# A change to a kernel

A Trainium2 kernel in Tile. Each change is traced through the code before it is run; then its result is given, and at the end why.

## The reference

~~~python
import jax, jax.numpy as jnp
from jax import lax
import numpy as np
D_MODEL = 1024
BATCH = 1
SEQ = 2048
DEPTH = 1
N_MIXERS = 4
EXPAND = 2
EXP_WIDTH = EXPAND * D_MODEL
CHUNK = 128
GM_HEADS = 8
GM_HEAD_DIM = EXP_WIDTH // GM_HEADS
CONV_WIDTH = 31
SHORT_CONV_WIDTH = 3
POOL_WINDOWS = (2, 4, 8, 16)
POOL_GROUP = EXP_WIDTH // len(POOL_WINDOWS)
EPS = 1e-6
N_GM = (DEPTH + 3) // N_MIXERS
N_CV = (DEPTH + 2) // N_MIXERS
N_SC = (DEPTH + 1) // N_MIXERS
N_PL = DEPTH // N_MIXERS
kernel_name = "hybrid_interleaved_conv_pool_gmlp_encoder"
def rmsnorm(x, g):
    xf = x.astype(jnp.float32)
    y = xf * lax.rsqrt(jnp.mean(xf * xf, axis=-1, keepdims=True) + EPS)
    return y.astype(x.dtype) * g
def layernorm(x, g, b):
    xf = x.astype(jnp.float32)
    mu = jnp.mean(xf, axis=-1, keepdims=True)
    xc = xf - mu
    y = xc * lax.rsqrt(jnp.mean(xc * xc, axis=-1, keepdims=True) + EPS)
    return y.astype(x.dtype) * g + b
def depthwise_conv(x, w, pad):
    return lax.conv_general_dilated(
        x, w[:, None, :], window_strides=(1,), padding=[(pad, pad)],
        dimension_numbers=("NWC", "WIO", "NWC"), feature_group_count=x.shape[-1])
def chunked_gmlp(h, w_in, ln_g, ln_b, sp_w, sp_b, w_out):
    bsz, seq, _ = h.shape
    u, v, z = jnp.split(h @ w_in, 3, axis=-1)
    u = jax.nn.gelu(u)
    v = layernorm(jax.nn.gelu(v), ln_g, ln_b)
    v = v.reshape(bsz, seq // CHUNK, CHUNK, GM_HEADS, GM_HEAD_DIM)
    v = jnp.einsum("hpq,bnqhc->bnphc", sp_w, v) + sp_b.T[None, None, :, :, None]
    v = v.reshape(bsz, seq, EXP_WIDTH)
    return (u * v * jax.nn.silu(z)) @ w_out
def conformer_conv(h, w_in, dw_w, dw_b, ln_g, ln_b, w_out):
    a, g, z = jnp.split(h @ w_in, 3, axis=-1)
    y = a * jax.nn.sigmoid(g)
    y = depthwise_conv(y, dw_w, CONV_WIDTH // 2) + dw_b
    y = jax.nn.silu(layernorm(y, ln_g, ln_b))
    return (y * jax.nn.silu(z)) @ w_out
def short_gated_conv(h, w_in, conv_w, w_out):
    bg, cg, v, z = jnp.split(h @ w_in, 4, axis=-1)
    y = bg * depthwise_conv(cg * v, conv_w, SHORT_CONV_WIDTH // 2)
    return (y * jax.nn.silu(z)) @ w_out
def multiscale_pool(h, w_in, pool_w, pool_b, scale, w_out):
    p, z = jnp.split(h @ w_in, 2, axis=-1)
    bsz, seq, _ = p.shape
    pf = p.astype(jnp.float32)
    cs = jnp.concatenate([jnp.zeros((bsz, 1, EXP_WIDTH), jnp.float32),
                          jnp.cumsum(pf, axis=1)], axis=1)
    t = jnp.arange(seq)
    outs = []
    for gi, w in enumerate(POOL_WINDOWS):
        sl = slice(gi * POOL_GROUP, (gi + 1) * POOL_GROUP)
        lo = jnp.clip(t - w // 2, 0, seq - 1)
        hi = jnp.clip(t + w - 1 - w // 2, 0, seq - 1)
        csg = cs[..., sl]
        win_sum = jnp.take(csg, hi + 1, axis=1) - jnp.take(csg, lo, axis=1)
        mean = win_sum / (hi - lo + 1).astype(jnp.float32)[None, :, None]
        d = (mean - pf[..., sl]).astype(p.dtype)
        outs.append(d @ pool_w[gi] + pool_b[gi])
    y = jnp.concatenate(outs, axis=-1) * scale
    return (y * jax.nn.silu(z)) @ w_out
def setup_inputs(seed: int = 0) -> dict:
    key = jax.random.key(seed)
    ks = iter(jax.random.split(key, 40))
    nrm = lambda shape, s: jax.random.normal(next(ks), shape, jnp.float32) * s
    D, E = D_MODEL, EXP_WIDTH
    return {
        "x": nrm((BATCH, SEQ, D), 1.0),
        "c": nrm((BATCH, D), 1.0),
        "norm_g": 1.0 + nrm((DEPTH, D), 0.02),
        "ada_w": nrm((DEPTH, D, 3 * D), 0.5 * D ** -0.5),
        "ada_b": nrm((DEPTH, 3 * D), 0.02),
        "gm_w_in": nrm((N_GM, D, 3 * E), D ** -0.5),
        "gm_ln_g": 1.0 + nrm((N_GM, E), 0.02),
        "gm_ln_b": nrm((N_GM, E), 0.02),
        "gm_sp_w": nrm((N_GM, GM_HEADS, CHUNK, CHUNK), CHUNK ** -0.5),
        "gm_sp_b": 1.0 + nrm((N_GM, GM_HEADS, CHUNK), 0.02),
        "gm_w_out": nrm((N_GM, E, D), E ** -0.5),
        "cv_w_in": nrm((N_CV, D, 3 * E), D ** -0.5),
        "cv_dw_w": nrm((N_CV, CONV_WIDTH, E), CONV_WIDTH ** -0.5),
        "cv_dw_b": nrm((N_CV, E), 0.02),
        "cv_ln_g": 1.0 + nrm((N_CV, E), 0.02),
        "cv_ln_b": nrm((N_CV, E), 0.02),
        "cv_w_out": nrm((N_CV, E, D), E ** -0.5),
        "sc_w_in": nrm((N_SC, D, 4 * E), D ** -0.5),
        "sc_conv_w": nrm((N_SC, SHORT_CONV_WIDTH, E), SHORT_CONV_WIDTH ** -0.5),
        "sc_w_out": nrm((N_SC, E, D), E ** -0.5),
        "pl_w_in": nrm((N_PL, D, 2 * E), D ** -0.5),
        "pl_w": nrm((N_PL, len(POOL_WINDOWS), POOL_GROUP, POOL_GROUP), POOL_GROUP ** -0.5),
        "pl_b": nrm((N_PL, len(POOL_WINDOWS), POOL_GROUP), 0.02),
        "pl_scale": 1.0 + nrm((N_PL, E), 0.1),
        "pl_w_out": nrm((N_PL, E, D), E ** -0.5),
        "final_g": 1.0 + nrm((D,), 0.02),
    }
def reference(x, c, norm_g, ada_w, ada_b,
              gm_w_in, gm_ln_g, gm_ln_b, gm_sp_w, gm_sp_b, gm_w_out,
              cv_w_in, cv_dw_w, cv_dw_b, cv_ln_g, cv_ln_b, cv_w_out,
              sc_w_in, sc_conv_w, sc_w_out,
              pl_w_in, pl_w, pl_b, pl_scale, pl_w_out,
              final_g):
    c_act = jax.nn.silu(c)
    for i in range(DEPTH):
        kind, j = i % N_MIXERS, i // N_MIXERS
        mod = c_act @ ada_w[i] + ada_b[i]
        shift, scale, gate = jnp.split(mod, 3, axis=-1)
        h = rmsnorm(x, norm_g[i]) * (1.0 + scale[:, None, :]) + shift[:, None, :]
        if kind == 0:
            y = chunked_gmlp(h, gm_w_in[j], gm_ln_g[j], gm_ln_b[j],
                             gm_sp_w[j], gm_sp_b[j], gm_w_out[j])
        elif kind == 1:
            y = conformer_conv(h, cv_w_in[j], cv_dw_w[j], cv_dw_b[j],
                               cv_ln_g[j], cv_ln_b[j], cv_w_out[j])
        elif kind == 2:
            y = short_gated_conv(h, sc_w_in[j], sc_conv_w[j], sc_w_out[j])
        else:
            y = multiscale_pool(h, pl_w_in[j], pl_w[j], pl_b[j], pl_scale[j], pl_w_out[j])
        x = x + gate[:, None, :] * y
    return rmsnorm(x, final_g)
_first_inputs = setup_inputs
def setup_inputs(seed=0):
    import zlib
    import numpy as np
    out = dict(_first_inputs(seed))
    spreads = {}
    factors = {'norm_g': 8.0,
     'ada_b': 3.457,
     'gm_ln_g': 8.0,
     'gm_ln_b': 8.0,
     'gm_sp_b': 8.0,
     'final_g': 2.807}
    for name, (base, spread) in spreads.items():
        noise = np.random.default_rng([zlib.crc32(name.encode()), seed]).standard_normal(out[name].shape)
        drawn = base * np.exp(spread * noise) if base else spread * noise
        out[name] = __import__('jax').numpy.asarray(drawn.astype(out[name].dtype))
    for name, factor in factors.items():
        out[name] = (out[name] * factor).astype(out[name].dtype)
    return out
_narrow_inputs = setup_inputs
def setup_inputs(seed=0):
    out = dict(_narrow_inputs(seed))
    wider = {'gm_ln_g': 4.5, 'gm_ln_b': 4.44, 'gm_sp_b': 4.64, 'final_g': 3.28}
    for name, times in wider.items():
        mean = out[name].mean()
        out[name] = (mean + times * (out[name] - mean)).astype(out[name].dtype)
    return out
_drawn_inputs = setup_inputs
def setup_inputs(seed=0):
    import zlib
    import numpy as np
    out = dict(_drawn_inputs(seed))
    spreads = {}
    factors = {}
    for name, (base, spread) in spreads.items():
        noise = np.random.default_rng([zlib.crc32(name.encode()), seed]).standard_normal(out[name].shape)
        drawn = base * np.exp(spread * noise) if base else spread * noise
        out[name] = __import__('jax').numpy.asarray(drawn.astype(out[name].dtype))
    for name, factor in factors.items():
        out[name] = (out[name] * factor).astype(out[name].dtype)
    return out
~~~

## The kernel

This version passes the check below.

~~~python
from contextlib import ExitStack
import concourse.bass as bass
import concourse.tile as tile
from concourse import mybir
from concourse.masks import make_identity
from concourse._compat import with_exitstack
F32 = mybir.dt.float32
F32R = mybir.dt.float32r
BF16 = mybir.dt.bfloat16
AF = mybir.ActivationFunctionType
ALU = mybir.AluOpType
PSUM = bass.MemoryType.PSUM
DRAM = bass.MemoryType.DRAM
P = 128
EPS = 1e-6
@with_exitstack
def kernel_body(
    ctx: ExitStack,
    tc: tile.TileContext,
    x: bass.AP,
    c: bass.AP,
    norm_g: bass.AP,
    ada_w: bass.AP,
    ada_b: bass.AP,
    w_in: bass.AP,
    ln_g: bass.AP,
    ln_b: bass.AP,
    sp_w: bass.AP,
    sp_b: bass.AP,
    w_out: bass.AP,
    final_g: bass.AP,
    out: bass.AP,
):
    nc = tc.nc
    T, D = x.shape
    E = w_out.shape[0]
    H = sp_w.shape[0]
    NB = 2
    TB = T // NB
    HT = TB // 2
    NCH = TB // P
    KD = D // P
    KH = KD // 2
    KE = E // P
    FU = E // H
    FB = 512
    NDB = D // FB
    const = ctx.enter_context(tc.tile_pool(name="const", bufs=1))
    spool = ctx.enter_context(tc.tile_pool(name="spool", bufs=1))
    wraw = ctx.enter_context(tc.tile_pool(name="wraw", bufs=2))
    whp = ctx.enter_context(tc.tile_pool(name="whp", bufs=4))
    wlp = ctx.enter_context(tc.tile_pool(name="wlp", bufs=4))
    cp = ctx.enter_context(tc.tile_pool(name="cp", bufs=15))
    small = ctx.enter_context(tc.tile_pool(name="small", bufs=2))
    acc = ctx.enter_context(tc.tile_pool(name="acc", bufs=6, space=PSUM))
    aux = ctx.enter_context(tc.tile_pool(name="aux", bufs=2, space=PSUM))
    dram = ctx.enter_context(tc.tile_pool(name="dram", bufs=1, space=DRAM))
    def acc_bank(name):
        return acc.tile([P, 512], F32, tag="acc", name=name)
    def aux_bank(name):
        return aux.tile([P, 512], F32, tag="aux", name=name)
    v_dram = [dram.tile([P, NCH, FU], F32, name=f"v_dram{j}") for j in range(H)]
    g_dram = [[dram.tile([P, TB], F32, name=f"g_dram{b}_{e}") for e in range(KE)] for b in range(NB)]
    h_dram = [dram.tile([P, TB], F32, name=f"h_dram{k}") for k in range(KD)]
    gate_dram = dram.tile([1, D], F32, name="gate_dram")
    addt_dram = dram.tile([P, KE, P], F32, name="addt_dram")
    ident = const.tile([P, P], F32, name="ident")
    make_identity(nc, ident)
    ones = const.tile([P, P], F32, name="ones")
    nc.vector.memset(ones, 1.0)
    mhalf = const.tile([P, NCH], F32, name="mhalf")
    nc.vector.memset(mhalf, -0.5)
    mscale = const.tile([P, KD], F32, name="mscale")
    mshift = const.tile([P, KD], F32, name="mshift")
    c_act = const.tile([P, KD], F32, name="c_act")
    lncols = const.tile([P, 2 * KE], F32, name="lncols")
    R_LG, R_LB = 0, KE
    spT = const.tile([P, H, P], F32, name="spT")
    wq = {
        "v": w_in[:, E:2 * E].rearrange("(k p) f -> p k f", p=P),
        "u": w_in[:, 0:E].rearrange("(k p) f -> p k f", p=P),
        "z": w_in[:, 2 * E:3 * E].rearrange("(k p) f -> p k f", p=P),
    }
    ada_v = ada_w.rearrange("(k p) n -> p k n", p=P)
    def rstd_of(ss, n, name):
        r = small.tile([P, n], F32, tag="rstd", name=name)
        m = small.tile([P, n], F32, tag="rstd_in", name=name + "_m")
        nc.vector.tensor_scalar(m, ss, 1.0 / D, EPS, op0=ALU.mult, op1=ALU.add)
        nc.gpsimd.tensor_tensor(r, m, mhalf[:, :n], op=ALU.pow)
        return r
    def normalize_x(xt, name, on_act=False):
        sq = c_tile(f"sq_{name}", (P, D), BF16)
        ss = small.tile([P, 1], F32, tag="ss", name=f"ss_{name}")
        nc.scalar.activation(sq, xt, AF.Square, accum_out=ss)
        r = rstd_of(ss, 1, f"r_{name}")
        if on_act:
            nc.scalar.activation(xt, xt, AF.Copy, scale=r)
        else:
            nc.vector.tensor_scalar(xt, xt, r, None, op0=ALU.mult)
    def split(hi, lo, src):
        nc.scalar.activation(hi, src, AF.Copy)
        nc.vector.tensor_tensor(lo, src, hi.bitcast(F32), op=ALU.subtract)
    def split_w(src, name, shape=(P, KH, P)):
        hi = whp.tile(list(shape), F32R, tag="hi", name=f"hi_{name}")
        lo = wlp.tile(list(shape), F32R, tag="lo", name=f"lo_{name}")
        split(hi, lo, src)
        return hi, lo
    def mm3(ps, sh, sl, mh, ml, first, last):
        nc.tensor.matmul(ps, lhsT=sh, rhs=mh, start=first, stop=False)
        nc.tensor.matmul(ps, lhsT=sh, rhs=ml, start=False, stop=False)
        nc.tensor.matmul(ps, lhsT=sl, rhs=mh, start=False, stop=last)
    def c_tile(name, shape=(P, HT), dt=F32):
        return cp.tile(list(shape), dt, tag="c", name=name)
    A11, A12, A22, S1, S2, S3, S4 = range(7)
    S = [[None] * KH for _ in range(7)]
    def s_slot(i, k, part, dt, name, shape=(P, HT)):
        return spool.tile(list(shape), dt, tag=f"s{part}{i}_{k}", name=name)
    def put(b, i, k, src):
        hi = s_slot(i, k, "h", F32R, f"sh_{b}_{i}_{k}")
        lo = s_slot(i, k, "l", F32R, f"sl_{b}_{i}_{k}")
        split(hi, lo, src)
        S[i][k] = (hi, lo)
    def comb(b, i, k, p, q, op, t=None):
        if t is None:
            t = c_tile(f"st_{b}_{i}_{k}")
        nc.vector.tensor_tensor(t, p, q, op=op)
        put(b, i, k, t)
        return t
    R_C, R_G, R_SH, R_SC, NR = 0, KD, 2 * KD, 3 * KD, 4 * KD
    NF = 6
    def mod_load(pool, j):
        if j % 3 == 2:
            aw = pool.tile([P, 2, KD, P], F32, tag="aw", name=f"aw_{j}")
        else:
            aw = wraw.tile([P, 2, KD, P], F32, tag="raw", name=f"aw_{j}")
        for s in range(2):
            nc.sync.dma_start(aw[:, s], ada_v[:, :, s * D + j * P:s * D + (j + 1) * P])
        return aw
    def mod_sum(j, aw):
        am = s_slot(A22, j % KH, "hl"[j // KH], F32, f"am_{j}", (P, 2, 2, P))
        for k in range(KD):
            a, ck = am[:, k % 2], c_act[:, k:k + 1]
            if k < 2:
                nc.scalar.activation(a, aw[:, :, k, :], AF.Copy, scale=ck)
            else:
                nc.vector.scalar_tensor_tensor(a, aw[:, :, k, :], ck, a, op0=ALU.mult, op1=ALU.add)
            if k == 3:
                yield None
        nc.vector.tensor_tensor(am[:, 0], am[:, 0], am[:, 1], op=ALU.add)
        pm = aux_bank(f"pm_{j}")
        for s in (1, 0):
            nc.tensor.matmul(
                pm[:, s:s + 1], lhsT=am[:, 0, s, :], rhs=ones[:, 0:1], start=True, stop=True
            )
        yield pm
    def mod_cols(cols, j, pm):
        nc.vector.tensor_tensor(
            mscale[:, j:j + 1], pm[:, 1:2], cols[:, R_SC + j:R_SC + j + 1], op=ALU.add
        )
        nc.vector.tensor_scalar(
            mscale[:, j:j + 1], mscale[:, j:j + 1], 1.0, cols[:, R_G + j:R_G + j + 1],
            op0=ALU.add, op1=ALU.mult,
        )
        nc.vector.tensor_tensor(
            mshift[:, j:j + 1], pm[:, 0:1], cols[:, R_SH + j:R_SH + j + 1], op=ALU.add
        )
    def modulate(out, src, k):
        nc.scalar.activation(
            out, src, AF.Identity, bias=mshift[:, k:k + 1], scale=mscale[:, k:k + 1]
        )
    def load_half(pool, m):
        tiles = []
        for ch in range(HT // P):
            xt = pool.tile([P, D], F32, tag="x", name=f"x_{m}_{ch}", bufs=4)
            t0 = m * HT + ch * P
            nc.sync.dma_start(xt, x[t0:t0 + P, :])
            tiles.append(xt)
        return tiles
    def transpose_half(tiles, m, k, bank):
        ps = bank(f"psx_{m}_{k}")
        for ch, xt in enumerate(tiles):
            nc.tensor.transpose(ps[:, ch * P:(ch + 1) * P], xt[:, k * P:(k + 1) * P], ident)
        return ps
    def first_load(k):
        src = w_in[k * P:(k + 1) * P, E:E + NF * FU].rearrange("p (j f) -> p j f", f=FU)
        pieces = []
        for i, (j0, j1) in enumerate(((0, 4), (4, NF))):
            raw = s_slot(S1 if k < KH else S2, k % KH, "hl"[i], F32, f"wf_{k}_{i}", (P, j1 - j0, P))
            nc.sync.dma_start(raw, src[:, j0:j1, 0:P])
            pieces.append(raw)
        return pieces
    def first_split(k, pieces):
        ws = []
        for i, raw in enumerate(pieces):
            n = raw.shape[1]
            hi = whp.tile([P, n, P], F32R, tag="hi", name=f"hi_wf_{k}_{i}")
            lo = wlp.tile([P, n, P], F32R, tag="lo", name=f"lo_wf_{k}_{i}")
            nc.scalar.activation(hi, raw, AF.Copy)
            nc.vector.tensor_tensor(lo, raw, hi.bitcast(F32), op=ALU.subtract)
            ws += [(hi[:, j, :], lo[:, j, :]) for j in range(n)]
        return ws
    class Unit:
        def __init__(self, b, kind, j):
            self.b, self.kind, self.j = b, kind, j
            self.name = f"{b}_{kind}_{j}"
            self.c1 = self.c11 = self.c12 = self.u2 = self.raw = None
            self.eng = nc.gpsimd if kind == "v" else nc.vector
            self.func = AF.Silu if kind == "z" else AF.Gelu_apprx_tanh
        def load(self):
            raw = wraw.tile([P, KD, FU], F32, tag="raw", name=f"raw_{self.name}")
            nc.sync.dma_start(raw, wq[self.kind][:, :, self.j * FU:(self.j + 1) * FU])
            self.raw = raw
            self.b11, self.b12 = raw[:, 0:KH, 0:P], raw[:, 0:KH, P:FU]
            self.b21, self.b22 = raw[:, KH:KD, 0:P], raw[:, KH:KD, P:FU]
        def prod(self, i, w, name):
            hi, lo = w
            ps = acc_bank(f"{name}_{self.name}")
            for k in range(KH):
                mm3(ps, hi[:, k, :], lo[:, k, :], *S[i][k], k == 0, k == KH - 1)
            return ps
        def tile(self, name):
            return c_tile(f"{name}_{self.name}")
        def finish(self, t):
            nc.scalar.activation(t, t, self.func)
        def add(self, ps, t, out=None):
            nc.vector.tensor_tensor(t if out is None else out, ps, t, op=ALU.add)
        def p1(self, ps=None):
            if ps is None:
                w = split_w(self.b11, f"b11_{self.name}")
                ps = self.prod(A11, w, "p1")
            self.c1 = self.tile("c1")
            nc.scalar.activation(self.c1, ps, AF.Copy)
        def t1(self):
            self.eng.tensor_tensor(self.b11, self.b12, self.b11, op=ALU.subtract)
        def p5(self):
            n = self.name
            w = split_w(self.b11, f"t1_{n}")
            nc.vector.tensor_tensor(self.b11, self.b22, self.b11, op=ALU.subtract)
            self.ps5 = self.prod(S1, w, "p5")
        def p6(self):
            n = self.name
            w = split_w(self.b11, f"t2_{n}")
            nc.vector.tensor_tensor(self.b11, self.b21, self.b11, op=ALU.subtract)
            self.eng.tensor_tensor(self.b12, self.b22, self.b12, op=ALU.subtract)
            ps = self.prod(S2, w, "p6")
            if self.c11 is None:
                self.u2 = self.tile("u2")
            else:
                self.u2 = self.c1
            self.u4 = self.tile("u4")
            self.add(ps, self.c1, self.u2)
            self.add(self.ps5, self.u2, self.u4)
        def p3(self):
            w = split_w(self.b22, f"b22_{self.name}")
            ps = self.prod(S4, w, "p3")
            self.c12 = self.tile("c12")
            self.add(ps, self.u4, self.c12)
            self.finish(self.c12)
        def p7(self):
            w = split_w(self.b12, f"t3_{self.name}")
            ps = self.prod(S3, w, "p7")
            self.c22 = self.tile("c22") if self.c12 is None else self.u4
            self.add(ps, self.u4, self.c22)
            self.finish(self.c22)
            self.add(ps, self.u2)
        def p4(self):
            w = split_w(self.b11, f"t4_{self.name}")
            ps = self.prod(A22, w, "p4")
            self.add(ps, self.u2)
            self.finish(self.u2)
        def p2(self, ps=None, tile=None):
            if ps is None:
                w = split_w(self.b21, f"b21_{self.name}")
                ps = self.prod(A12, w, "p2")
            if tile is not None:
                self.c11 = tile
            else:
                self.c11 = self.tile("c11") if self.u2 is None else self.c1
            self.add(ps, self.c1, self.c11)
            self.finish(self.c11)
        def parts(self):
            return {(0, 0): self.c11, (0, 1): self.c12, (1, 0): self.u2, (1, 1): self.c22}
    def after_v(u, m, f, ct, stats):
        n = f"{u.name}_{m}_{f}"
        ps = aux_bank(f"psv_{n}")
        for i in range(HT // P):
            nc.tensor.transpose(ps[:, i * P:(i + 1) * P], ct[:, i * P:(i + 1) * P], ident)
        vt = c_tile(f"vt_{n}", (P, HT // P, P))
        nc.scalar.activation(vt, ps.rearrange("p (i f) -> p i f", f=P), AF.Copy)
        c0 = m * (HT // P)
        for i in range(HT // P):
            nc.vector.bn_stats(stats[:, c0 + i, 2 * u.j + f, :], vt[:, i, :])
        nc.sync.dma_start(
            v_dram[u.j][:, c0:c0 + HT // P, f * P:(f + 1) * P], vt
        )
    def load_v(b, j, mv, lr):
        vt = vp.tile([P, NCH, FU], F32, tag="v", name=f"vn_{b}_{j}")
        nc.sync.dma_start(vt, v_dram[j])
        for ch in range(NCH):
            nc.vector.tensor_scalar(
                vt[:, ch, :], vt[:, ch, :], mv[:, ch, 0:1], lr[:, ch:ch + 1],
                op0=ALU.subtract, op1=ALU.mult,
            )
        at = vp.tile([P, 2, P], F32, tag="at", name=f"at_{b}_{j}")
        nc.sync.dma_start(at, addt_dram[:, 2 * j:2 * j + 2, :])
        return vt, at
    def after_u(u, m, f, vt, at):
        cb = 2 * u.j + f
        n = f"{u.name}_{m}_{f}"
        pm = aux_bank(f"pmix_{n}")
        for i in range(NCH // 2):
            nc.tensor.matmul(
                pm[:, i * P:(i + 1) * P],
                lhsT=vt[:, m * (NCH // 2) + i, f * P:(f + 1) * P], rhs=spT[:, u.j, :],
                start=True, stop=True,
            )
        t = c_tile(f"t_{n}", (P, NCH // 2, P))
        nc.vector.scalar_tensor_tensor(
            t, pm.rearrange("p (n t) -> p n t", t=P), lncols[:, R_LG + cb:R_LG + cb + 1],
            at[:, f:f + 1, :].broadcast_to([P, NCH // 2, P]), op0=ALU.mult, op1=ALU.add,
        )
        ct = u.parts()[m, f]
        nc.vector.tensor_tensor(ct, ct, t.rearrange("p n t -> p (n t)"), op=ALU.mult)
    def after_z(u, uu, m, f):
        ct = u.parts()[m, f]
        nc.vector.tensor_tensor(ct, uu.parts()[m, f], ct, op=ALU.mult)
        nc.sync.dma_start(g_dram[u.b][2 * u.j + f][:, m * HT:(m + 1) * HT], ct)
    def prepare_ln():
        lrows = c_tile("lrows", (P, P))
        nc.sync.dma_start(lrows[0:KE, :], ln_g.rearrange("o (k p) -> (o k) p", p=P))
        nc.sync.dma_start(lrows[KE:2 * KE, :], ln_b.rearrange("o (k p) -> (o k) p", p=P))
        ps = aux_bank("ps_lrows")
        nc.tensor.transpose(ps[:, :2 * KE], lrows[:2 * KE, :], ident[:2 * KE, :2 * KE])
        nc.vector.tensor_copy(lncols, ps[:, :2 * KE])
    def prepare_spatial(g):
        sp_sb = c_tile(f"sp_sb_{g}", (P, 4, P))
        nc.sync.dma_start(sp_sb, sp_w[4 * g:4 * g + 4].rearrange("h p q -> p h q"))
        spb = c_tile(f"spb_{g}", (P, 4, P))
        nc.sync.dma_start(
            spb,
            sp_b[4 * g:4 * g + 4].rearrange("(o h) p -> o h p", o=1).broadcast_to([P, 4, P]),
        )
        ps = aux_bank(f"ps_sp_{g}")
        for i in range(4):
            nc.tensor.transpose(ps[:, i * P:(i + 1) * P], sp_sb[:, i, :], ident)
        nc.vector.tensor_copy(
            spT[:, 4 * g:4 * g + 4, :], ps.rearrange("p (h q) -> p h q", q=P)
        )
        ps = aux_bank(f"ps_rs_{g}")
        nc.tensor.matmul(ps, lhsT=ones, rhs=spT[:, 4 * g:4 * g + 4, :], start=True, stop=True)
        at = vp.tile([P, 4, 2, P], F32, tag="v", name=f"addt_{g}")
        for i in range(4):
            for f in range(2):
                cb = (4 * g + i) * 2 + f
                nc.vector.scalar_tensor_tensor(
                    at[:, i, f, :], ps[:, i * P:(i + 1) * P],
                    lncols[:, R_LB + cb:R_LB + cb + 1], spb[:, i, :],
                    op0=ALU.mult, op1=ALU.add,
                )
        nc.sync.dma_start(
            addt_dram[:, 8 * g:8 * g + 8, :], at.rearrange("p h f q -> p (h f) q")
        )
    def prepare_gate(n, gate_sum):
        k, db = divmod(n, NDB)
        sl = slice(db * FB, (db + 1) * FB)
        gw = c_tile(f"gw_{n}", (P, FB))
        nc.sync.dma_start(gw, ada_v[:, k, 2 * D + db * FB:2 * D + (db + 1) * FB])
        ck = c_act[:, k:k + 1]
        if k == 0:
            nc.vector.tensor_scalar(gate_sum[:, sl], gw, ck, None, op0=ALU.mult)
        else:
            nc.vector.scalar_tensor_tensor(
                gate_sum[:, sl], gw, ck, gate_sum[:, sl], op0=ALU.mult, op1=ALU.add
            )
    def finish_gate(gate_sum):
        for b in range(NDB):
            ps = aux_bank(f"ps_gate_{b}")
            sl = slice(b * FB, (b + 1) * FB)
            grow = c_tile(f"grow_{b}")
            nc.sync.dma_start(grow[0:1, :], ada_b[:, 2 * D + b * FB:2 * D + (b + 1) * FB])
            nc.tensor.matmul(ps, lhsT=ones, rhs=gate_sum[:, sl], start=True, stop=True)
            nc.vector.tensor_tensor(grow[0:1, :], ps[0:1, :], grow[0:1, :], op=ALU.add)
            nc.sync.dma_start(gate_dram[:, sl], grow[0:1, :])
    def prepare_h(tp):
        xt = vp.tile([P, 2, D], F32, tag="v", name=f"x_1_{tp}")
        t0 = TB + tp * 2 * P
        nc.sync.dma_start(xt, x[t0:t0 + 2 * P, :].rearrange("(i p) d -> p i d", p=P))
        for i in range(2):
            normalize_x(xt[:, i, :], f"1_{tp}_{i}", True)
        for k2 in range(KD // 2):
            ps = aux_bank(f"psh_{tp}_{k2}")
            ht = c_tile(f"ht_{tp}_{k2}", (P, 2, 2 * P))
            for kk in range(2):
                k = 2 * k2 + kk
                for i in range(2):
                    nc.tensor.transpose(
                        ps[:, (2 * kk + i) * P:(2 * kk + i + 1) * P],
                        xt[:, i, k * P:(k + 1) * P], ident,
                    )
            for kk in range(2):
                k = 2 * k2 + kk
                modulate(ht[:, kk, :], ps[:, 2 * kk * P:2 * (kk + 1) * P], k)
                nc.sync.dma_start(h_dram[k][:, tp * 2 * P:(tp + 1) * 2 * P], ht[:, kk, :])
    NT = 6
    def out_load(b, n):
        q, e = divmod(n, KE)
        if e % 2 == 0:
            pair = wraw.tile([P, 2, D], F32, tag="raw", name=f"wr_{b}_{n}")
            nc.sync.dma_start(
                pair, w_out[e * P:(e + 2) * P, :].rearrange("(i p) d -> p i d", p=P)
            )
            out_pairs[0] = pair
        gr = c_tile(f"gr_{b}_{n}")
        nc.sync.dma_start(gr, g_dram[b][e][:, q * HT:(q + 1) * HT])
        return out_pairs[0][:, e % 2, :], gr
    out_pairs = [None]
    def out_split(b, n, raw, held=None):
        wr, gr = raw
        name = f"{b}_{n}"
        if held is None:
            gh, gl = c_tile(f"gh_{name}", dt=F32R), c_tile(f"gl_{name}", dt=F32R)
            split(gh, gl, gr)
            ws = [
                split_w(wr[:, db * FB:(db + 1) * FB], f"o{db}_{name}", (P, FB))
                for db in range(NDB)
            ]
            return gh, gl, ws
        t = []
        for m in range(held * 6, held * 6 + 6):
            t.append(s_slot(m // 8, m % 8 // 2, "hl"[m % 2], F32R, f"held_{m}"))
        split(t[0], t[1], gr)
        ws = [(t[2], t[3]), (t[4], t[5])]
        for db in range(NDB):
            split(*ws[db], wr[:, db * FB:(db + 1) * FB])
        return t[0], t[1], ws
    stats = const.tile([P, NCH, KE, 6], F32, name="stats")
    mv = const.tile([P, NCH, 2], F32, name="mv")
    lm = const.tile([P, NCH], F32, name="lm")
    lr = const.tile([P, NCH], F32, name="lr")
    def layer_norm():
        for ch in range(NCH):
            nc.vector.bn_aggr(mv[:, ch, :], stats[:, ch])
        nc.vector.tensor_scalar(lm, mv[:, :, 1], EPS, None, op0=ALU.add)
        nc.gpsimd.tensor_tensor(lr, lm, mhalf, op=ALU.pow)
    gate_sum = None
    for b in range(NB):
        order = range(H) if b else [*range(NF, H), *range(NF)]
        units = [Unit(b, "v", j) for j in order]
        for j in range(H):
            units += [Unit(b, "u", j), Unit(b, "z", j)]
        done = set()
        def after_c11(u):
            after_v(u, 0, 0, u.c11, stats)
            done.add((u.j, 0, 0))
        if b == 0:
            with tc.tile_pool(name="start", bufs=1) as st:
                rows = st.tile([P, P], F32, name="rows")
                nc.sync.dma_start(rows[R_C:R_C + KD, :], c.rearrange("o (k p) -> (o k) p", p=P))
                nc.sync.dma_start(
                    rows[R_G:R_G + KD, :], norm_g.rearrange("o (k p) -> (o k) p", p=P)
                )
                nc.sync.dma_start(
                    rows[R_SH:R_SH + 2 * KD, :],
                    ada_b[:, 0:2 * D].rearrange("o (k p) -> (o k) p", p=P),
                )
                cols = st.tile([P, NR], F32, name="cols")
                ps_r = aux_bank("ps_rows")
                nc.tensor.transpose(ps_r[:, :NR], rows[:NR, :], ident[:NR, :NR])
                nc.scalar.activation(c_act, ps_r[:, R_C:R_C + KD], AF.Silu)
                nc.vector.tensor_copy(cols, ps_r[:, :NR])
                aws, wf, pm = {0: mod_load(st, 0)}, {}, {}
                xh = load_half(st, 0)
                for k in (0, 1, 2):
                    if k:
                        aws[k] = mod_load(st, k)
                    wf[k] = first_load(k)
                a1, first, firsts = [], [], units[H - NF:H]
                def take_a1(k):
                    ps = transpose_half(xh, 0, k, acc_bank if k < 5 else aux_bank)
                    t = s_slot(S4, k % KH, "hl"[k // KH], F32, f"a1_{k}")
                    if k == 0:
                        modulate(t, ps, k)
                    elif k in (1, 3):
                        nc.vector.tensor_copy(t, ps)
                    else:
                        nc.scalar.activation(t, ps, AF.Copy)
                    a1.append(t)
                with tc.manual_schedule(engines={mybir.EngineType.DVE}):
                    _, pm[0] = mod_sum(0, aws[0])
                    for ch, xt in enumerate(xh):
                        normalize_x(xt, f"0_{ch}")
                    mod_cols(cols, 0, pm[0])
                    for k in range(KD):
                        take_a1(k)
                    ws = first_split(0, wf[0])
                    _, pm[1] = mod_sum(1, aws[1])
                    for k in range(KD):
                        if k + 3 < KD:
                            aws[k + 3] = mod_load(st, k + 3)
                            wf[k + 3] = first_load(k + 3)
                        if k == 2:
                            x2 = load_half(st, 1)
                        if k == 4:
                            for u in units[:H - NF]:
                                u.load()
                        if k + 2 < KD:
                            sums = mod_sum(k + 2, aws[k + 2])
                            if k < 4:
                                next(sums)
                        if k + 1 < KD:
                            mod_cols(cols, k + 1, pm[k + 1])
                        if k:
                            modulate(a1[k], a1[k], k)
                        i = A11 if k < KH else A12
                        put(0, i, k % KH, a1[k])
                        if k + 2 < KD:
                            *_, pm[k + 2] = sums
                        for j in range(NF):
                            if k % KH == 0:
                                if k:
                                    firsts[j].p1(first[j])
                                    first[j] = acc_bank(f"p2_{j}")
                                else:
                                    first.append(acc_bank(f"p1_{j}"))
                            mm3(
                                first[j], *ws[j], *S[i][k % KH],
                                k % KH == 0, k % KH == KH - 1,
                            )
                        if k + 1 < KD:
                            ws = first_split(k + 1, wf[k + 1])
                for ch, xt in enumerate(x2):
                    normalize_x(xt, f"0_{4 + ch}", True)
                u6, u7 = units[:2]
                a2 = {}
                tmp4 = st.tile([P, KH, HT], F32, tag="aw", name="st_0")
                tmp = [tmp4[:, k] for k in range(KH)]
                def take_a2(k):
                    for kk in (k, k + KH):
                        ps = transpose_half(x2, 1, kk, aux_bank)
                        a2[kk] = s_slot(S3, k, "hl"[kk // KH], F32, f"a2_{kk}")
                        modulate(a2[kk], ps, kk)
                def sum1(k):
                    comb(0, S1, k, a2[k], a2[k + KH], ALU.add, tmp[k])
                def c11_of(j, tile=None):
                    firsts[j].p2(first[j], tile)
                take_a2(0)
                c11_of(0)
                u6.p1()
                u6.t1()
                take_a2(1)
                sum1(0)
                c11_of(1)
                u6.p2()
                take_a2(2)
                sum1(1)
                c11s = st.tile([P, 2, HT], F32, tag="x", name="c11s_0", bufs=4)
                take_a2(3)
                sum1(2)
                c11_of(2, c11s[:, 0])
                u7.p1()
                u7.t1()
                sum1(3)
                c11_of(3, c11s[:, 1])
                u7.p2()
                u6.p5()
                for k in range(KH):
                    comb(0, S2, k, tmp[k], a1[k], ALU.subtract, tmp[k])
                after_c11(firsts[0])
                after_c11(firsts[1])
                u7.p5()
                u6.p6()
                c11s = st.tile([P, 2, HT], F32, tag="x", name="c11s_1", bufs=4)
                c11_of(4, c11s[:, 0])
                c11_of(5, c11s[:, 1])
                for k in range(KH):
                    comb(0, S3, k, a1[k], a2[k], ALU.subtract)
                u6.p7()
                for k in range(KH):
                    put(0, A22, k, a2[k + KH])
                u6.p4()
                for k in range(KH):
                    comb(0, S4, k, a1[k + KH], tmp[k], ALU.subtract, tmp[k])
                u6.p3()
                for j in range(2, NF):
                    after_c11(firsts[j])
        scope = ExitStack()
        vp = scope.enter_context(tc.tile_pool(name=f"vp{b}", bufs=2))
        heads = {}
        def side(i):
            nonlocal gate_sum
            if i == 0:
                prepare_ln()
            elif i < 3:
                prepare_spatial(i - 1)
            elif i < 7:
                prepare_h(i - 3)
            if i == 3:
                gate_sum = vp.tile([P, D], F32, name="gate_sum", bufs=1)
            if 0 <= i - 4 < KD * NDB:
                prepare_gate(i - 4, gate_sum)
            if i - 4 == KD * NDB:
                finish_gate(gate_sum)
        def after(i):
            u = units[i]
            for n, (m, f) in enumerate(((0, 1), (1, 1), (1, 0), (0, 0))):
                if u.kind == "v":
                    if (u.j, m, f) not in done:
                        after_v(u, m, f, u.parts()[m, f], stats)
                elif u.kind == "u":
                    after_u(u, m, f, *heads[u.j])
                else:
                    after_z(u, units[i - 1], m, f)
                if n < 3:
                    yield
            if b == 0 and i < len(units) - 1:
                side(i)
            if i == H - 1:
                layer_norm()
                heads[0] = load_v(b, 0, mv, lr)
            elif u.kind == "u":
                heads.pop(u.j)
                if u.j + 1 < H:
                    heads[u.j + 1] = load_v(b, u.j + 1, mv, lr)
            yield
        def project(i, u):
            rest = after(i - 1) if i else iter(())
            if u.raw is None:
                u.load()
                if u.c1 is None:
                    u.p1()
                u.t1()
            if b or i > 1:
                u.p5()
            if b or i > 0:
                u.p6()
                next(rest, None)
                u.p3()
                next(rest, None)
                if i == len(units) - 1:
                    for _ in rest:
                        pass
                u.p7()
                next(rest, None)
                u.p4()
                next(rest, None)
        for i, u in enumerate(units):
            project(i, u)
            if i == len(units) - 1:
                scope.close()
                oscope = ExitStack()
                op = oscope.enter_context(tc.tile_pool(name=f"out{b}", bufs=1))
                gate = op.tile([P, D], F32, name=f"gate_{b}")
                nc.sync.dma_start(gate, gate_dram.broadcast_to([P, D]))
                fg = op.tile([P, D], F32, name=f"fg_{b}")
                nc.sync.dma_start(
                    fg, final_g.rearrange("(o d) -> o d", o=1).broadcast_to([P, D])
                )
                loads = {n: out_load(b, n) for n in range(2)}
                preps = {0: out_split(b, 0, loads.pop(0))}
            if u.c11 is None:
                u.p2()
        for _ in after(len(units) - 1):
            pass
        last = b == NB - 1
        pending, po, pt = [], {}, {}
        NM = 2 * KE - (NT if last else 0)
        banks = [(ch, db) for ch in range(HT // P) for db in range(NDB)]
        def out_mm(q, e, ch, db):
            gh, gl, ws = preps[q * KE + e]
            cs = slice(ch * P, (ch + 1) * P)
            mm3(po[ch, db], gh[:, cs], gl[:, cs], *ws[db], e == 0, e == KE - 1)
        def gated(q, ch, db):
            t = c_tile(f"yt_{b}_{q}_{ch}_{db}")
            nc.vector.tensor_tensor(
                t, po[ch, db], gate[:, db * FB:(db + 1) * FB], op=ALU.mult
            )
            return t
        def load_y(q, ch):
            y = op.tile([P, D], F32, tag="y", name=f"y_{b}_{q}_{ch}", bufs=2)
            t0 = b * TB + q * HT + ch * P
            nc.sync.dma_start(y, x[t0:t0 + P, :])
            return y, out[t0:t0 + P, :]
        def finish(q, ch, pt, y=None):
            y, dst = y or load_y(q, ch)
            for db in range(NDB):
                sl = slice(db * FB, (db + 1) * FB)
                nc.vector.tensor_tensor(y[:, sl], y[:, sl], pt[ch, db], op=ALU.add)
            sq = c_tile(f"sqy_{b}_{q}_{ch}", (P, D), BF16)
            ss = small.tile([P, 1], F32, tag="ss", name=f"ssy_{b}_{q}_{ch}")
            nc.scalar.activation(sq, y, AF.Square, accum_out=ss)
            r = rstd_of(ss, 1, f"ry_{b}_{q}_{ch}")
            nc.vector.scalar_tensor_tensor(y, y, r, fg, op0=ALU.mult, op1=ALU.mult)
            nc.sync.dma_start(dst, y)
        for n in range(NM):
            q, e = divmod(n, KE)
            if n + 2 < 2 * KE:
                loads[n + 2] = out_load(b, n + 2)
            if n + 1 < NM:
                preps[n + 1] = out_split(b, n + 1, loads.pop(n + 1))
            for ch, db in banks:
                if e == 0:
                    name = f"po_{b}_{q}_{ch}_{db}"
                    po[ch, db] = (aux_bank if (ch, db) in banks[6:] else acc_bank)(name)
                out_mm(q, e, ch, db)
            if pending and e % 2 == 1:
                finish(*pending.pop(0))
            if not last and e % 8 == 3:
                k = 2 * q + e // 8
                at = op.tile([P, 2, 2, HT], F32, name=f"a_{k}", tag="a")
                for i in range(2):
                    nc.sync.dma_start(
                        at[:, i].rearrange("p m t -> p (m t)"), h_dram[k + i * KH]
                    )
                a11, a21, a12, a22 = at[:, 0, 0], at[:, 0, 1], at[:, 1, 0], at[:, 1, 1]
                put(1, A11, k, a11)
                s1 = comb(1, S1, k, a21, a22, ALU.add)
                s2 = comb(1, S2, k, s1, a11, ALU.subtract)
                comb(1, S4, k, a12, s2, ALU.subtract)
                put(1, A12, k, a12)
                comb(1, S3, k, a11, a21, ALU.subtract)
                put(1, A22, k, a22)
            if e == KE - 3:
                ys = [load_y(q, ch) for ch in range(2)] + [None, None]
            if e == KE - 1:
                pt = {bk: gated(q, *bk) for bk in banks}
                pending = [(q, ch, pt, ys[ch]) for ch in range(HT // P)]
        if not last:
            for args in pending:
                finish(*args)
        else:
            for n in range(NM, 2 * KE):
                if n + 2 < 2 * KE:
                    loads[n + 2] = out_load(b, n + 2)
                preps[n] = out_split(b, n, loads.pop(n), n - NM)
            for ch in range(HT // P):
                y, dst = load_y(1, ch)
                ss = small.tile([P, NDB], F32, tag="ss2", name=f"ss2_{ch}")
                for db in range(NDB):
                    sl = slice(db * FB, (db + 1) * FB)
                    for e in range(KE - NT, KE):
                        out_mm(1, e, ch, db)
                    nc.vector.tensor_tensor(y[:, sl], y[:, sl], gated(1, ch, db), op=ALU.add)
                    sq = c_tile(f"sqy_{b}_1_{ch}_{db}", (P, FB), BF16)
                    nc.scalar.activation(sq, y[:, sl], AF.Square, accum_out=ss[:, db:db + 1])
                st1 = small.tile([P, 1], F32, tag="ss", name=f"st1_{ch}")
                nc.vector.tensor_tensor(st1, ss[:, 0:1], ss[:, 1:2], op=ALU.add)
                r = rstd_of(st1, 1, f"ry_{b}_1_{ch}")
                for db in range(NDB):
                    sl = slice(db * FB, (db + 1) * FB)
                    nc.vector.scalar_tensor_tensor(
                        y[:, sl], y[:, sl], r, fg[:, sl], op0=ALU.mult, op1=ALU.mult
                    )
                    nc.sync.dma_start(dst[:, sl], y[:, sl])
        oscope.close()
_INS = [
    "x", "c", "norm_g", "ada_w", "ada_b", "gm_w_in", "gm_ln_g", "gm_ln_b",
    "gm_sp_w", "gm_sp_b", "gm_w_out", "final_g",
]
def kernel(**inputs):
    import numpy as _np
    import concourse.bacc as _bacc
    import concourse.tile as _tile
    from concourse import mybir as _mybir
    from concourse.bass_utils import run_bass_kernel_spmd as _run
    nc = _bacc.Bacc("TRN2", target_bir_lowering=False, num_devices=1)
    arrays, args = {}, []
    for name in _INS:
        a = _np.asarray(inputs[name])
        if name in ("x", "ada_w", "gm_w_in", "gm_sp_w", "gm_sp_b", "gm_w_out"):
            a = a.reshape(a.shape[1:])
        a = _np.ascontiguousarray(a)
        arrays[f"in_{name}_dram"] = a
        args.append(
            nc.dram_tensor(
                f"in_{name}_dram", a.shape, _mybir.dt.from_np(a.dtype), kind="ExternalInput"
            ).ap()
        )
    shape = arrays["in_x_dram"].shape
    args.append(
        nc.dram_tensor("out_dram", shape, _mybir.dt.float32, kind="ExternalOutput").ap()
    )
    with _tile.TileContext(nc) as tc:
        kernel_body(tc, *args)
    r = _run(nc, [arrays], core_ids=[0])
    return r.results[0]["out_dram"].reshape((1, *shape))
~~~

## The check

Each version is built for the chip and then run in the instruction-level simulator with its race detector on. The run must end, and the outputs must be finite and agree with the reference within bounds. A version can fail by a data race, a semaphore race, a deadlock, NaN or inf, wrong values, a read of memory that it has not written, or a refusal by the build. The simulator fills memory that was never written with NaN and refuses most reads of bytes that still belong to an earlier tile. Tile gives a tile its slot at its first write; tiles of one tag take their slots in the order in which the code first writes them, while other ready work may be reordered; a deadlock over slots is found when the kernel is built.

## Change 1, to the kernel above

~~~diff
--- before.py
+++ after.py
@@ -1,4 +1,5 @@
 from contextlib import ExitStack
+from functools import partial
 import concourse.bass as bass
 import concourse.tile as tile
 from concourse import mybir
@@ -442,7 +443,8 @@
             nc.vector.bn_aggr(mv[:, ch, :], stats[:, ch])
         nc.vector.tensor_scalar(lm, mv[:, :, 1], EPS, None, op0=ALU.add)
         nc.gpsimd.tensor_tensor(lr, lm, mhalf, op=ALU.pow)
-    gate_sum = None
+    gate_sum = vp = None
+    carry = []
     for b in range(NB):
         order = range(H) if b else [*range(NF, H), *range(NF)]
         units = [Unit(b, "v", j) for j in order]
@@ -584,7 +586,11 @@
                 for j in range(2, NF):
                     after_c11(firsts[j])
         scope = ExitStack()
-        vp = scope.enter_context(tc.tile_pool(name=f"vp{b}", bufs=2))
+        def open_vp():
+            nonlocal vp
+            vp = scope.enter_context(tc.tile_pool(name=f"vp{b}", bufs=2))
+        if not carry:
+            open_vp()
         heads = {}
         def side(i):
             nonlocal gate_sum
@@ -633,6 +639,10 @@
                 u.p5()
             if b or i > 0:
                 u.p6()
+                while carry:
+                    carry.pop(0)()
+                    if not carry:
+                        open_vp()
                 next(rest, None)
                 u.p3()
                 next(rest, None)
@@ -725,8 +735,9 @@
                 pt = {bk: gated(q, *bk) for bk in banks}
                 pending = [(q, ch, pt, ys[ch]) for ch in range(HT // P)]
         if not last:
-            for args in pending:
+            for args in pending[:2]:
                 finish(*args)
+            carry = [partial(finish, *args) for args in pending[2:]] + [oscope.close]
         else:
             for n in range(NM, 2 * KE):
                 if n + 2 < 2 * KE:
@@ -751,7 +762,7 @@
                         y[:, sl], y[:, sl], r, fg[:, sl], op0=ALU.mult, op1=ALU.mult
                     )
                     nc.sync.dma_start(dst[:, sl], y[:, sl])
-        oscope.close()
+            oscope.close()
 _INS = [
     "x", "c", "norm_g", "ada_w", "ada_b", "gm_w_in", "gm_ln_g", "gm_ln_b",
     "gm_sp_w", "gm_sp_b", "gm_w_out", "final_g",
~~~

### Trace

1. The diff, in order.
 - It imports `partial`.
 - `gate_sum = vp = None` and `carry = []` become locals of `kernel_body`.
 - The `vp{b}` pool is opened through `open_vp()`, at once only when `carry` is empty.
 - In `project`, after `u.p6()`, a loop pops and calls every entry of `carry`, then opens `vp`.
 - At the end of block 0 only `pending[:2]` is finished. The entries for `pending[2:]` become `partial(finish, *args)`, with `oscope.close` last.
 - `oscope.close()` now runs directly only in the `last` branch.
 - The memory touched: pool `out0` (tags `y`, `a`, names `gate_0`, `fg_0`), pool `vp1`, tag `c` of `cp`, tags `ss`, `rstd`, `rstd_in` of `small`, and the rows of `x` and `out`.

2. Is `vp` bound before its first use? Block 0: `carry` is `[]`, so `if not carry: open_vp()` opens `vp0`. `side` and `load_v` then read the shared cell that `nonlocal vp` writes. Block 1: `carry` has three entries, so the opening is put off. `project(0, ...)` has `b` true, so it reaches the `while carry:` loop after `u.p6()`. The third pop calls the old `oscope.close`, `carry` is then empty, and `open_vp()` runs. The first block-1 user of `vp` is `load_v(b, 0, mv, lr)` at `i == H - 1`, long after. This closes.

3. Is the pool order kept last-in first-out? The order is: `vp0` opened, `scope.close()` in block 0, `out0` opened, `out0` closed inside `project(0)`, `vp1` opened. `vp1` and `out0` are never open together, so no space grows. `oscope.close` is bound to block 0's object before `oscope` is assigned again at the last unit of block 1. In block 1 the `else` branch closes `out1`. This closes.

4. Which entries does `carry` hold? In block 0, `NM = 32`. At `n = 29` (q = 1, e = 13 = `KE - 3`) the line `ys = [load_y(q, ch) for ch in range(2)] + [None, None]` loads y for ch 0 and 1 only. At `n = 31` the line `pending = [(q, ch, pt, ys[ch]) ...]` makes (1,0), (1,1), (1,2), (1,3). The q = 0 set was popped at e = 1, 3, 5, 7. So `pending[:2]` takes the two with loaded y, and `carry` takes (1, 2, pt, None) and (1, 3, pt, None).

5. Do the tag `c` slots still suffice? Eight `yt` tiles are written. `finish` for ch 0 and 1 releases four of them after `sqy` of each. Four `yt` tiles (ch 2, 3) stay. Unit 0 then writes `c1` in `p1` and `u2` and `u4` in `p6`, which makes 7 live, and each carried `finish` adds one `sqy`. That is at most 8 of `bufs=15`, so no first write waits on something later. The `pt` dictionary is an argument of the partial, so the assignment to `pt` at the start of the block-1 tail does not disturb it. PSUM: `po` was evacuated by `gated` at e = 15, so `acc` and `aux` are free for `p1`, `p5` and `p6`. This closes.

6. Which values do the free names in `finish` have when a carried call runs? `finish` and `load_y` are nested functions of `kernel_body`. `b`, `op`, `fg`, `x` and `out` are cells of that one frame, read at the call. `partial` freezes only `q, ch, pt, y`. The call takes place inside `project(0, ...)` of the second trip of `for b in range(NB)`.
 - `op` and `fg` are assigned again only at the last unit of block 1, so they still name `out0` and `fg_0`, which is open. This part is right.
 - `load_y` is still block 0's function, but it reads the same cells.
 - `b` is 1 already.

7. Follow `b`. In `finish`, `y, dst = y or load_y(q, ch)` with y None calls `load_y(1, 2)`. There `t0 = b * TB + q * HT + ch * P` gives 1024 + 512 + 256 = 1792, where block 0 needs 768. The second gives 1920 instead of 896. So `x[1792:1920]` is loaded, the gated result for rows 768 to 895 is added, and the result goes to `out[1792:1920]`. Likewise for 1920. All accesses are within the 2048 rows, so nothing is out of bounds, and the shapes are the same, so the build has no shape to refuse.

8. Does any other line write `out[768:1024]`? Block 0's writers are q = 0 (rows 0 to 511) and q = 1 with ch 0, 1 (rows 512 to 767). Block 1's are rows 1024 to 1535 from `finish` at q = 0 and rows 1536 to 2047 from the tail's `load_y(1, ch)`. No other line has `out` as destination. Rows 768 to 1023 are therefore never written on any schedule.

9. Rows 1792 to 2047 are written twice: by the carried calls early in block 1 and by the tail. Could that be a race? Both writes are DMAs from the sync queue, and the Trainium skill says on its DMA page that one queue does not order two DMAs, so a completion wait is needed. Tile records write-after-write dependencies and places the waits, and the same-named `out` rows are in both. The later write holds the right values, so these rows end right. No race follows from the printed lines.

10. Duplicate names: the carried call makes `y_1_1_2` and `ry_1_1_2`, and the tail makes both again. Tiles made in loops under a default variable name already repeat names and share a tag, so a repeated name is not shown to be refused. The printed lines do not decide further.

11. Operands of the carried `finish` are those of block 0's: VectorE and ScalarE on SBUF tiles, and `pow` on GpSimd from SBUF. None is new in kind.

12. Ranking. The certain fault is step 8: 256 rows of `out` get no write, because `b` is looked up late in `load_y`. The build, the slots and the pool order hold. The simulator fills never-written memory with NaN, and those output rows are such memory, so the output is expected to be non-finite there. If the output buffer were preset to something finite, the same rows would be plain wrong values. The forecast is NaN in the output.

Verdict before the run: it produces NaN or inf (chance of passing: 2 in 100).

### Result

The version produced NaN or inf.

~~~text
output 0 (1, 2048, 1024): relative error nan (under 2e-2 is asked for); farthest at (0, 768, 0): nan for 1.7896668910980225; 262144 of 2097152 elements are not finite
~~~

## Trying a fix

Steps 7 and 8 found this fault: 262144 elements are 256 rows of 1024, and (0, 768, 0) opens the unwritten rows 768 to 1023. A repair must give the carried calls block 0's `b`; binding it at definition leaves the deferral as it is.

~~~diff
--- before.py
+++ after.py
@@ -686,10 +686,10 @@
             )
             return t
-        def load_y(q, ch):
+        def load_y(q, ch, b=b):
             y = op.tile([P, D], F32, tag="y", name=f"y_{b}_{q}_{ch}", bufs=2)
             t0 = b * TB + q * HT + ch * P
             nc.sync.dma_start(y, x[t0:t0 + P, :])
             return y, out[t0:t0 + P, :]
-        def finish(q, ch, pt, y=None):
+        def finish(q, ch, pt, y=None, b=b):
             y, dst = y or load_y(q, ch)
             for db in range(NDB):
~~~

Block 0's `load_y` is still the one in force inside `project(0, ...)`, so its default 0 gives `t0` 768 and 896, and every row is written once. `finish` gets the same default, which also ends the repeated names. No tile, slot or pool changes, and the failing run already reached the comparison with the same order of work. The remaining risk is a second fault hidden behind the NaN, which the exact count makes small. Chance of passing: 96 in 100.

The patched version passed the check.

The rows now land and the comparison passes; the patched version was not run on a chip. The patch cures the fault and gives up nothing: both calls stay deferred into `project(0, ...)`. By the code, passing `load_y(q, ch)` in the `carry` list would also give the right rows, with the loads issued earlier; no run tested that. In `finish`, `b` enters only names, and no run tested that hunk alone, so its need is not proven.

## Why change 1 failed

The deciding rule is Python's late binding, visible in the code: a nested function reads an outer variable when it is called, and `partial` freezes only the arguments it is given. Before the change every `finish` ran within its own trip of `for b in range(NB)`, so the value read was the right one. A chip would be harmed too: the program holds no write to those rows.

The trace in hindsight. Steps 6 to 8 decided it, and the message and the passing patched version bear them out.

Step 5's bound of 8 holds, but its wording is off in one place: the adds in `finish`, not `sqy`, are the last readers of the `yt` tiles.

Step 9's ordering of the two writes to rows 1792 to 2047 rests on Tile's tracking, and step 10 left repeated names open. The failing version built and ran to an output comparison, and its message names no race, which settles both for the simulator. In the patched version neither question arises.

To carry over. When a change defers a call to a nested function past the end of a loop trip, list each name that function and its helpers read from the loop, and recompute its addresses with the values those names hold at the call.
